# A change to a kernel

A Trainium2 kernel in raw Bass for eight cores. Each change is traced through the code before it is run; then its result is given, and at the end why.

## The inputs

From the reference program:

~~~python
D_MODEL = 1024
BATCH = 4
SEQ = 8192
DEPTH = 1
N_MEM = 256
HEAD_DIM = 64
N_ATTN_HEADS = 8
N_MEM_HEADS = 4
POOL_WINDOWS = (2, 4, 8, 16)
N_POOL_GROUPS = 4
POOL_GROUP_DIM = 64
D_ATTN = N_ATTN_HEADS * HEAD_DIM
D_POOL = N_POOL_GROUPS * POOL_GROUP_DIM
D_XMEM = N_MEM_HEADS * HEAD_DIM
D_MIX = D_ATTN + D_POOL + D_XMEM
D_IN = 3 * D_ATTN + D_POOL + D_XMEM
DILATED = ((128, 1), (512, 4), (2048, 16))
BLK = 128
D_FF = 4 * D_MODEL
EPS = 1e-6
kernel_name = 'hymba_dilated_pool_memory_layer'
def setup_inputs(seed: int = 0) -> dict:
    key = jax.random.key(seed)
    ks = jax.random.split(key, 13)
    def nrm(k, shape, fan_in):
        return jax.random.normal(k, shape, jnp.float32) * (fan_in ** -0.5)
    def gain(k, shape):
        return 1.0 + 0.1 * jax.random.normal(k, shape, jnp.float32)
    return {
        'x': jax.random.normal(ks[0], (BATCH, SEQ, D_MODEL), jnp.float32),
        'mem': jax.random.normal(ks[1], (BATCH, N_MEM, D_MODEL), jnp.float32),
        'g_mix': gain(ks[2], (DEPTH, D_MODEL)),
        'w_in': nrm(ks[3], (DEPTH, D_MODEL, D_IN), D_MODEL),
        'g_mem': gain(ks[4], (DEPTH, D_MODEL)),
        'w_mem_kv': nrm(ks[5], (DEPTH, D_MODEL, 2 * D_XMEM), D_MODEL),
        'w_pool': nrm(ks[6], (DEPTH, N_POOL_GROUPS, POOL_GROUP_DIM, POOL_GROUP_DIM), POOL_GROUP_DIM),
        'pool_scale': gain(ks[7], (DEPTH, D_POOL)),
        'w_out': nrm(ks[8], (DEPTH, D_MIX, D_MODEL), D_MIX),
        'g_ffn': gain(ks[9], (DEPTH, D_MODEL)),
        'w_ff1': nrm(ks[10], (DEPTH, D_MODEL, D_FF), D_MODEL),
        'w_ff2': nrm(ks[11], (DEPTH, D_FF, D_MODEL), D_FF),
        'g_final': gain(ks[12], (D_MODEL,)),
    }
~~~

## The kernel

This version passes the check below. Parts that the changes do not touch are left out, as marked.

~~~python
import numpy as np
from contextlib import ExitStack
import concourse.bass as bass
import concourse.mybir as mybir
from concourse.bass_utils import run_bass_kernel_spmd
F32 = mybir.dt.float32
BF16 = mybir.dt.bfloat16
AF = mybir.ActivationFunctionType
ALU = mybir.AluOpType
D = 1024
SEQ = 8192
NB = 4
TOK = 512
NHALO = 4
NOWN = 8
EPS = 1e-6
NRING = 3
KSLOTS = 5
P_V, P_K, P_Q, P_UM = 0, 1, 2, 3
P_WOUT = 4
# ... lines 21 to 24 left out
G_MIX, G_FFN, G_FIN, G_MEM = 0, 1, 2, 3
class Buf:
    __slots__ = ("name", "w", "r")
    def __init__(self, name):
        self.name = name
        self.w = None
        self.r = []
class DmaSem:
    __slots__ = ("sem", "val")
    def __init__(self, sem):
        self.sem = sem
        self.val = 0
class Tracker:
    def __init__(self, nc, es):
        self.nc = nc
        self.eng = {"pe": nc.tensor, "act": nc.scalar, "dve": nc.vector,
                    "pool": nc.gpsimd, "sp": nc.sync}
        self.sem = {k: es.enter_context(nc.semaphore("sem_" + k)) for k in self.eng}
        self.cnt = {k: 0 for k in self.eng}
        self.waited = {}
        self.nwaits = 0
        self.ninst = {k: 0 for k in self.eng}
    def wait(self, e, tok):
        if tok is None:
            return
        sem, val, prod = tok
        if prod == "pe" and e == "pe":
            return
        key = (e, id(sem))
        if self.waited.get(key, 0) >= val:
            return
        self.waited[key] = val
        self.eng[e].wait_ge(sem, val)
        self.nwaits += 1
    def _pre(self, e, reads, writes):
        for b in reads:
            self.wait(e, b.w)
        for b in writes:
            self.wait(e, b.w)
            for t in b.r:
                self.wait(e, t)
# ... lines 66 to 71 left out
    def op(self, e, fn, reads=(), writes=(), mark=True):
        self._pre(e, reads, writes)
        ins = fn()
        self.ninst[e] += 1
        if mark:
            self.cnt[e] += 1
            ins.then_inc(self.sem[e], 1)
            tok = (self.sem[e], self.cnt[e], e)
        else:
            tok = (self.sem[e], self.cnt[e] + 1, e)
        self._post(tok, reads, writes)
        return tok
    def dma(self, e, dsem, out, in_, reads=(), writes=(), **kw):
        self._pre(e, reads, writes)
        ins = self.eng[e].dma_start(out=out, in_=in_, **kw)
        self.ninst[e] += 1
        dsem.val += 16
        ins.then_inc(dsem.sem, 16)
        tok = (dsem.sem, dsem.val, "dma")
        self._post(tok, reads, writes)
        return tok
def build_nc(n_own=NOWN, races=False):
    nc = bass.Bass("TRN2", target_bir_lowering=False, **(dict(detect_race_conditions=True) if races else {}))
    NT = NHALO + n_own
    def din(name, shape, dtype=F32):
        return nc.dram_tensor(name, shape, dtype, kind="ExternalInput").ap()
    xh = din("xh", [NHALO + NOWN, 128, 8, TOK])
# ... lines 99 to 101 left out
    gcol = din("gcol", [128, 4, 8])
# ... lines 103 to 105 left out
    csm = din("csm", [128, 8])
    cpc = din("cpc", [128, 2, 16])
    outd = nc.dram_tensor("out", [NOWN, 128, 8, TOK], F32, kind="ExternalOutput").ap()
    sc = nc.dram_tensor("wscratch", [NPIECES, 128, 4096], BF16).ap()
    vs = nc.dram_tensor("vscratch", [2, TOK, 768], BF16).ap()
    with ExitStack() as es:
        T = Tracker(nc, es)
        def sb(name, shape, dtype):
            return es.enter_context(nc.sbuf_tensor(name, shape, dtype))
        def psum(name, shape, dtype):
            return es.enter_context(nc.psum_tensor(name, shape, dtype))
        def dsem(name):
            return DmaSem(es.enter_context(nc.semaphore(name)))
        def bufs(name, n):
            return [Buf(f"{name}{i}") for i in range(n)]
        ring = [sb(f"ring{i}", [128, 4096], BF16) for i in range(NRING)]
        b_ring = bufs("ring", NRING)
        ring_sem = [dsem(f"ringsem{i}") for i in range(NRING)]
        cast_sem = [dsem(f"castsem{i}") for i in range(NRING)]
        wb_sem = [dsem(f"wbsem{i}") for i in range(NRING)]
        KT = sb("KT", [128, 4, KSLOTS * TOK], BF16)
        b_KT = bufs("KT", KSLOTS)
        Vd1 = sb("Vd1", [128, 5, 4 * 192], BF16)
        b_Vd1 = bufs("Vd1_", 5)
        Vd4 = sb("Vd4", [128, KSLOTS, 4, 4 * 192], BF16)
        b_Vd4 = bufs("Vd4_", KSLOTS)
# ... lines 132 to 135 left out
        U = sb("U", [128, 2, 16 + TOK], F32)
        b_U = Buf("U")
# ... lines 138 to 140 left out
        b_dT = Buf("dT")
        yT = sb("yT", [128, 8, TOK], BF16)
        b_yT = bufs("yT", 8)
# ... lines 144 to 146 left out
        X = [sb(f"X{i}", [128, 8, TOK], F32) for i in range(2)]
        b_X = [bufs(f"X{i}_", 8) for i in range(2)]
        x_sem = {q: [[dsem(f"xsem_{q}{i}_{h}") for h in range(2)] for i in range(3)] for q in ("sp", "pool")}
        out_sem = [[dsem(f"osem{i}_{h}") for h in range(2)] for i in range(2)]
# ... lines 151 to 158 left out
        def xbuf(j):
            return (1, 0, 2, 1, 0, 1)[j] if j <= NHALO + 1 else (j + 1) % 2
        NPB = 4
        Pbuf = [sb(f"P{i}", [128, 2, TOK], BF16) for i in range(NPB)]
        b_P = bufs("P", NPB)
        den = sb("den", [128, TOK], F32)
        val = sb("val", [128, TOK], F32)
        b_den, b_val = bufs("den", 2), bufs("val", 2)
        sq = [sb(f"sq{i}", [128, TOK], F32) for i in range(2)]
        b_sq = bufs("sq", 2)
        acc = [sb(f"acc{i}", [128, TOK], F32) for i in range(2)]
# ... lines 170 to 176 stand in the diff
        wpool = sb("wpool", [128, 2, 128], BF16)
        b_wp = Buf("wpool")
        gc = sb("gc", [128, 4, 8], F32)
        csm_t = sb("csm_t", [128, 8], F32)
        cpc_t = sb("cpc_t", [128, 2, 16], F32)
        b_g = Buf("g")
        ones = sb("ones", [128, 128], F32)
        b_ones = Buf("ones")
        mm = [psum(f"mm{i}", [128, 512], F32) for i in range(2)]
        b_mm = bufs("mm", 2)
        scb = [psum(f"sc{i}", [128, 2, 512], F32) for i in range(2)]
# ... lines 188 to 194 stand in the diff
        vsr_sem = {q: [dsem(f"vsr_{q}{i}") for i in range(2)] for q in ("sp", "pool")}
        vsr1_sem = dsem("vsrnat")
# ... lines 197 to 205 stand in the diff
        T.op("dve", lambda: nc.vector.memset(U[:], 0.0), writes=[b_U])
        T.op("dve", lambda: nc.vector.memset(vmA[:], 1.0), writes=[b_vm])
        def load_x(q, i, src):
            for h in range(2):
                T.dma(q, x_sem[q][i][h], X[i][:, 4 * h:4 * h + 4, :], src[:, 4 * h:4 * h + 4, :],
                      writes=b_X[i][4 * h:4 * h + 4])
        def cast_piece(q_, dsem_, dst, b_dst, idx, wb=None):
            T.dma("pool", dsem_, dst, wall[idx], writes=b_dst)
# ... lines 214 to 219 left out
        q_sem, kvm_sem, mem_sem, c_sem = dsem("qsem"), dsem("kvmsem"), dsem("memsem"), dsem("csem")
        qwb_sem = dsem("qwbsem")
        memf = yT[:].rearrange("p a t -> p (a t)").bitcast(F32).rearrange("p (k t) -> p k t", k=8)
        SLOT = {P_V: 0, P_UM: 1, P_K: 2}
        def load_w(pi):
            T.dma("pool", cast_sem[SLOT[pi]], ring[SLOT[pi]][:], wall[pi], writes=[b_ring[SLOT[pi]]])
        xq_sem = [[dsem(f"xq{i}_{h}") for h in range(4)] for i in range(2)]
        vq_sem, kq_sem = [dsem(f"stv{i}") for i in range(4)], [dsem(f"stk{i}") for i in range(4)]
# ... lines 228 to 231 left out
        st_V = [(flat[:, 0:1024], b_Vd4[3:4]), (flat[:, 1024:2048], b_Vd4[3:5]), (flat[:, 2048:3072], b_Vd4[4:5]),
                (y_st[:, 0:1024], b_yT[0:4])]
        st_K = [(y_st[:, 1024:2048], b_yT[4:8]), (e16_st[:, 0:1024], [b_E16]), (e16_st[:, 1024:2048], [b_E16]),
                (e1_st[:, 0:1024], [b_E])]
        b_stV, b_stK = bufs("stV", 4), bufs("stK", 4)
        b_wq = {P_V: bufs("wqV", 4), P_K: bufs("wqK", 4)}
        def load_quarters(i, src):
            for h in range(4):
                T.dma("sp", xq_sem[i][h], X[i][:, 2 * h:2 * h + 2, :], src[:, 2 * h:2 * h + 2, :],
                      writes=b_X[i][2 * h:2 * h + 2])
        def stage_w(pi, st_, b_st, sems):
            for h in range(4):
                T.dma("sp", sems[h], st_[h][0], wall[pi][:, 1024 * h:1024 * h + 1024], writes=[b_st[h]])
        def cast_w(pi, st_, b_st, h, e):
            out = ring[SLOT[pi]][:, 1024 * h:1024 * h + 1024]
            if e == "act":
                tok = T.op("act", lambda: nc.scalar.copy(out=out, in_=st_[h][0]), reads=[b_st[h]], writes=[b_wq[pi][h]])
            else:
                tok = T.op("dve", lambda: nc.vector.tensor_copy(out=out, in_=st_[h][0]), reads=[b_st[h]],
                           writes=[b_wq[pi][h]])
            for b_ in st_[h][1]:
                b_.r = b_.r + [tok]
            b_ring[SLOT[pi]].w = tok
        def prefill4(s_):
# ... lines 256 to 277 stand in the diff
        def load_q():
            T.dma("pool", q_sem, aT_lo, wall[P_Q], writes=b_aT[0:8] + b_X[2])
        def const_loads():
            T.dma("pool", c_sem, wpool[:], cwpool, writes=[b_wp])
            T.dma("pool", c_sem, E1[:], cE1, writes=[b_E])
            T.dma("pool", c_sem, E16[:], cE16, writes=[b_E16])
            b_wp.w = b_E.w = b_E16.w
        def write_back(pi):
            if pi == P_Q:
                T.dma("sp", qwb_sem, sc[pi], aT_lo, reads=b_aT[0:8], writes=[b_scp[pi]])
            else:
                s_ = SLOT[pi]
                T.dma("sp", wb_sem[s_], sc[pi], ring[s_][:], reads=[b_ring[s_]], writes=[b_scp[pi]])
# ... lines 291 to 303 left out
        def ring_issue():
# ... lines 305 to 309 left out
            if idx in done:
                T.dma("sp", ring_sem[s], ring[s][:], sc[idx], reads=[b_scp[idx]], writes=[b_ring[s]])
                return
            T.dma("pool", cast_sem[s], ring[s][:], wall[idx], writes=[b_ring[s]])
            if turn.get(idx, 0) == j - NHALO:
                done.add(idx)
                T.dma("sp", wb_sem[s], sc[idx], ring[s][:], reads=[b_ring[s]], writes=[b_scp[idx]])
# ... lines 317 to 325 left out
        def next_mm():
            i = cnt["mm"] % 2
            cnt["mm"] += 1
            return mm[i], b_mm[i]
        def mm_ops(out_ap, b_out, trip, lo=0, hi=None):
            n = len(trip)
            hi = n if hi is None else hi
            for i in range(lo, hi):
                l, r, rd = trip[i]
                T.op("pe", lambda: nc.tensor.matmul(out_ap, lhsT=l, rhs=r, start=(i == 0), stop=(i == n - 1)),
                     reads=rd, writes=[b_out], mark=(i == n - 1))
        def evac(e, out, in_, reads, writes):
            if e == "act":
                T.op("act", lambda: nc.scalar.copy(out=out, in_=in_), reads=reads, writes=writes)
            else:
                T.op("dve", lambda: nc.vector.tensor_copy(out=out, in_=in_), reads=reads, writes=writes)
        class LN:
# ... lines 343 to 349 stand in the diff
                cnt["sq"] += 1
                s_, bs_ = self.sq[i][0][:, 0:self.n], self.sq[i][1]
                T.op("act", lambda: nc.scalar.activation(out=s_, in_=self.x3[:, k, :], func=AF.Square),
                     reads=[self.b_x[k]], writes=[bs_])
                if k == 0:
# ... lines 355 to 363 left out
            def stat(self):
                m_, bm_ = next_mm()
                mm_ops(m_[:, 0:self.n], bm_, [(ones[:], self.acc, [b_ones] + self.b_acc)])
                self.rstd(m_, bm_)
            def rstd(self, m_, bm_):
                T.op("act", lambda: nc.scalar.activation(out=self.acc, in_=m_[:, 0:self.n], func=AF.Ln, bias=EPS),
                     reads=[bm_], writes=self.b_acc)
                T.op("act", lambda: nc.scalar.activation(out=self.acc, in_=self.acc, func=AF.Exp, scale=-0.5),
                     reads=self.b_acc, writes=self.b_acc)
            def gain(self, k, in_place=False):
                g_ = gc[:, self.gi, k:k + 1]
# ... lines 375 to 385 stand in the diff
                     reads=self.b_acc, writes=[self.b_x[k]])
            def norm(self, k):
# ... lines 388 to 394 stand in the diff
            return hT, b_hT
        def stage_A(j):
            h3, bh = hbuf(j)
# ... lines 398 to 404 stand in the diff
            slot = j % KSLOTS
            groups = []
            st = {}
            def take(name, pi):
                if j <= NHALO + 1 and pi == P_Q:
                    st[name] = (aT_lo.rearrange("p (k c) -> p k c", k=8), b_aT[0:8])
                elif j <= NHALO + 1:
                    s = SLOT[pi]
                    st[name] = (ring[s][:].rearrange("p (k c) -> p k c", k=8), [b_ring[s]])
                else:
                    piece, b_ = ring_take(pi)
                    st[name] = (piece[:].rearrange("p (k c) -> p k c", k=8), [b_])
            def sweep(trips, outs, q):
                for k in (2 * q, 2 * q + 1):
# ... lines 419 to 437 stand in the diff
                        take("u", P_UM)
                    pk, bp = st["u"]
                    sweep([[(pk[:, k, ol * 128:(ol + 1) * 128], h3[:, k, :], bp + [bh[k]]) for k in range(8)]
                           for ol in range(4)], SC_EARLY, q)
                    if q == 3:
                        for ol in range(4):
                            fevac(P_UM, ol, *SC_EARLY[ol])
# ... lines 445 to 456 left out
                def f():
                    for h_ in hs:
                        h_()
                return f
            def vhalves(b, last):
                def one():
                    if b == 0:
                        take("v", P_V)
                    pk, bp = st["v"]
                    return ([(h_tok(b, k), pk[:, k, :], bp + [bh[k]]) for k in range(8)],)
# ... lines 467 to 473 stand in the diff
                    dst, bd = vt[:, b, :], [b_vt[b]]
                    bd[0].r = bd[0].r + [t_ for a_ in b_aT[8:16] for t_ in a_.r]
                else:
# ... lines 477 to 484 stand in the diff
                    w_ = vsw_sem[vq][b]
                    T.dma(vq, w_, vs[j % 2][b * 128:(b + 1) * 128, :], dst,
                          reads=bd, writes=[b_vs[j % 2]] if b == 0 else [])
                    toks.append((w_.sem, w_.val, "dma"))
                if last:
                    if j > NHALO:
                        ring_issue()
                    if NHALO - 1 <= j <= NHALO:
                        read_v()
            def read_v():
                for t_ in toks:
                    T.wait(vq, t_)
                T.dma(vq, vsr_sem[vq][j % 2], Vd4[:, slot, :, :].rearrange("p r e -> p (r e)"),
                      vs[j % 2].rearrange("(c r) e -> c (r e)", r=4), reads=[b_vs[j % 2]], writes=[b_Vd4[slot]])
                if j == NHALO + 1:
                    for a_ in b_aT[8:16]:
                        a_.r = a_.r + toks
                    T.dma(vq, vsr1_sem, Vd1[:, 0:4, :], vs[j % 2].rearrange("(b p) e -> p b e", p=128),
                          reads=[b_vs[j % 2]], writes=b_Vd1[0:4])
            toks = []
            vq = "sp" if j <= NHALO + 1 else "pool"
            def fhalves(name, pi, ol, last):
                def one():
                    if name not in st:
                        take(name, pi)
                    pk, bp = st[name]
                    return ([(pk[:, k, ol * 128:(ol + 1) * 128], h3[:, k, :], bp + [bh[k]]) for k in range(8)],)
                def out(m_, bm_):
                    fevac(pi, ol, m_[:], bm_)
                    if last and own and not (j == NHALO or (j == NHALO + 1 and pi == P_Q)):
                        ring_issue()
# ... lines 516 to 531 stand in the diff
                elif pi == P_Q:
                    evac("act", Q[:, ol, :].rearrange("p (r c) -> p r c", r=4),
                         m_.rearrange("p (c r) -> p r c", r=4), [bm_], [b_Q[ol]])
                elif ol < 2:
                    evac("act" if j == NHALO else "dve", U[:, ol, 16:16 + TOK], m_, [bm_], [b_U])
# ... lines 537 to 543 stand in the diff
                under += [h_ for ol in range(4) for h_ in fhalves("k", P_K, ol, ol == 3)]
                under += [h_ for ol in range(2) for h_ in fhalves("q", P_Q, ol, False)]
                return under, [fgroup("q", P_Q, ol, ol == 3) for ol in range(2, 4)], read_v
# ... lines 547 to 559 stand in the diff
            for mp in range(2):
                for kc in range(2):
                    batches.append(dict(
                        qk=[(0, 4, kmT[:, mp, kc * 128:(kc + 1) * 128], QM[:, mp, :])], qk_reads=[b_km, b_QM[mp]],
                        mask=None, pv=[(0, 4, vmA[:, kc, :], None)], v0=mp * 192, pv_reads=[b_vm],
# ... lines 565 to 594 left out
        def front(bt):
            si, pi = cnt["sc"] % 2, cnt["P"] % NPB
            cnt["sc"] += 1
            cnt["P"] += 1
            s_, bs_, P_, bP_ = scb[si], b_sc[si], Pbuf[pi], b_P[pi]
# ... lines 600 to 619 left out
        def back(bt):
            P_, bP_ = bt["P"]
            n = len(bt["pv"])
            for hh in range(2):
                v0 = bt["v0"] + 64 * hh
                for i, (sec, ns, l, oo) in enumerate(bt["pv"]):
# ... lines 626 to 631 left out
                    elif oo is not None:
                        o_ = o_[:, 128 * oo[1]:128 * oo[1] + 128]
# ... lines 634 to 639 left out
            ch = bt["post"]
# ... lines 641 to 650 left out
        def pool_steps(j):
# ... lines 652 to 656 left out
            def add(out, in0, in1, rd, wr):
                ops.append(lambda: T.op("dve", lambda: nc.vector.tensor_tensor(out=out, in0=in0, in1=in1, op=ALU.add),
                                        reads=rd, writes=wr))
            for ch in range(2):
# ... lines 661 to 676 left out
                for s_, bs_, p0 in halves:
                    ops.append(lambda s_=s_, bs_=bs_, p0=p0, ch=ch, Uc=Uc, inv=inv: T.op(
                        "dve", lambda: nc.vector.scalar_tensor_tensor(
                            out=dT[p0:p0 + 64, ch, :].rearrange("p (r c) -> p r c", r=4),
# ... lines 681 to 687 stand in the diff
                cnt["sc"] += 1
                for ch in range(2):
                    mm_ops(s_[:, ch, :], bs_, [(wpool[:, ch, :], dT[:, ch, :], [b_wp, b_dT])])
# ... lines 691 to 697 stand in the diff
            T.op("dve", lambda: nc.vector.tensor_copy(out=U[:, :, 0:16], in_=U[:, :, TOK:TOK + 16]),
                 reads=[b_U], writes=[b_U])
        KORD = [6, 7, 4, 5, 0, 1, 2, 3]
        def stage_I(j):
            xi, bxi = X[j % 2], b_X[j % 2]
            st = {}
            def group(d):
                def f():
                    if d % 4 == 0:
                        piece, b_ = ring_take(P_WOUT + d // 4)
                        st["p"] = (piece[:].rearrange("p (k c) -> p k c", k=8), b_)
                    pk, bp = st["p"]
                    m_, bm_ = next_mm()
                    c0 = (d % 4) * 128
                    mm_ops(m_[:], bm_, [(pk[:, k, c0:c0 + 128], yT[:, k, :], [bp, b_yT[k]]) for k in KORD])
                    T.op("dve", lambda: nc.vector.tensor_tensor(out=xi[:, d, :], in0=xi[:, d, :], in1=m_[:], op=ALU.add),
                         reads=[bm_], writes=[bxi[d]])
                    if d % 4 == 3:
                        ring_issue()
                return f
            return [group(d) for d in range(8)]
        def load_last():
            dst = hT[:].rearrange("p a t -> p (a t)")
            if P_FF2 + 7 in done:
                T.dma("sp", last_sem[0], dst, sc[P_FF2 + 7], reads=[b_scp[P_FF2 + 7]], writes=b_hT)
            else:
                T.dma("pool", kvm_sem, dst, wall[P_FF2 + 7], writes=b_hT)
        PARTS = [(0, 256), (256, 384), (384, 512)]
        b_last = [bufs(f"last{i}_", 8) for i in range(len(PARTS))]
        def stage_K(j, late=None, parts=None):
            xi, bxi = X[j % 2], b_X[j % 2]
            groups = []
            st = {}
# ... lines 731 to 738 left out
            def ff1(f_):
                def f():
                    release()
                    if f_ % 4 == 0:
                        piece, b_ = ring_take(P_FF1 + f_ // 4)
# ... lines 744 to 813 left out
        def store(j, h):
            i = j % 2
            T.dma("pool", out_sem[i][h], outd[j - NHALO][:, 4 * h:4 * h + 4, :], X[i][:, 4 * h:4 * h + 4, :],
                  reads=b_X[i][4 * h:4 * h + 4])
        def run(groups, side):
            side = sorted(side, key=lambda t: t[0])
            p = 0
            for s, g in enumerate(groups):
                while p < len(side) and side[p][0] <= s:
                    side[p][1]()
                    p += 1
                g()
            while p < len(side):
                side[p][1]()
                p += 1
# ... lines 829 to 866 left out
        def mem_groups():
            pk = aT_hi.rearrange("p (k c) -> p k c", k=8)
# ... lines 869 to 873 left out
            ln = LN(memf, b_yT, G_MEM, MemOut(), b_mT, (val, b_val), n=256, early=True)
# ... lines 875 to 879 left out
            def vgroup(kc):
                m_, bm_ = next_mm()
                mm_ops(m_[:, 0:256], bm_, [(mT[k][:, kc * 128:(kc + 1) * 128], pk[:, k, 256:512], b_aT[8:16] + [b_mT[k]])
                                           for k in range(8)])
                evac("dve", vmA[:, kc, :].rearrange("p (c s d) -> p c s d", c=2, s=3)[:, :, 0::2, :],
                     m_[:, 0:256].rearrange("p (c s d) -> p c s d", c=2, s=2), [bm_], [b_vm])
            return ln, [lambda: kgroup(0), lambda: kgroup(1), lambda: vgroup(0), lambda: vgroup(1)]
        lns = [stage_A(j) for j in range(NHALO + 2)]
        def squares(ln, at, d, lo=0, hi=8):
# ... lines 889 to 967 stand in the diff
        side = [(8, lambda: [T.wait("sp", (T.sem["pe"], T.cnt["pe"], "pe"))]
                 + [write_back(p_) for p_ in (P_V, P_K, P_UM, P_Q)])]
        side += ln_side(mln, 0, 0.3, 4, 4.2, 0.3)
        if two:
            side += ln_side(lns[j + 1], 7, 0.5, 15.8, 16, 0.5)
        pst = pool_steps(j)
        side += [(5.5 + 0.6 * i_, f) for i_, f in enumerate(pst[:-1])] + [(16.5, pst[-1])]
        run(stage_B(j)[0] + mg, side)
# ... lines 976 to 981 stand in the diff
        else:
            for _ in range(3):
                ring_issue()
            att_over(j, [])
            tail = []
        fin = None
        last_sem = [dsem(f"lastsem{k}") for k in range(8)]
        for j in range(NHALO, NT):
            last = j + 1 == NT
# ... lines 991 to 993 left out
            groups = stage_I(j) + (tail if first else [] if last else nb[0])
# ... lines 995 to 997 left out
            if last:
                side = [(d + 1.2, lambda d=d: ln2.gain(d)) for d in range(8)]
                side += [(d + 1.5, lambda d=d: ln2.square(d)) for d in range(8)]
            else:
                side = [(d + 2, lambda d=d: ln2.square(d)) for d in range(8)]
# ... lines 1003 to 1012 left out
            side = [] if last else [(50 + 2 * d + 0.5, lambda d=d: fin.square(d)) for d in range(8)]
# ... lines 1014 to 1021 left out
            if last:
# ... lines 1023 to 1030 left out
                for i, (lo, hi) in enumerate(PARTS):
# ... lines 1032 to 1036 left out
                    def put(n_, k, i=i, lo=lo, hi=hi):
                        T.dma("sp" if n_ % 2 == 0 or i + 1 < len(PARTS) else "act", last_sem[k], outd[n_own - 1][:, k, lo:hi], xl[:, k, lo:hi],
# ... lines 1039 to 1058 left out
        for d_ in last_sem:
            nc.sync.wait_ge(d_.sem, d_.val)
        for i in range(2):
            for h in range(2):
                nc.sync.wait_ge(out_sem[i][h].sem, out_sem[i][h].val)
        for d_ in wb_sem + [qwb_sem]:
            nc.sync.wait_ge(d_.sem, d_.val)
# ... lines 1066 to 1104 left out
    gcol = np.stack([f(g).reshape(8, 128).T for g in (g_mix[0], g_ffn[0], g_final, g_mem[0])], axis=1)
# ... lines 1106 to 1120 left out
    for ch in range(2):
# ... lines 1122 to 1128 left out
    for core in range(8):
        b, half = core // 2, core % 2
        xh = np.zeros(((NHALO + NOWN) * TOK, D), np.float32)
# ... lines 1132 to 1135 left out
        csm = np.zeros((128, 8), np.float32)
        csm[:, 0] = float(half)
        cpc = np.ones((128, 2, 16), np.float32)
        for ch in range(2):
# ... lines 1140 to 1147 left out
        m.update(xh=_feature_major(xh, False), xr=_feature_major(xh[NHALO * TOK:], True),
                 memd=np.ascontiguousarray(mem[b].reshape(256, 8, 128).transpose(2, 1, 0)), csm=csm, cpc=cpc)
# ... lines 1150 to 1160 left out
    for core in range(8):
# ... lines 1162 to 1164 left out
~~~

## The check

Each version is built for the chip and then run in the instruction-level simulator with its race detector on. The run must end, and the outputs must be finite and agree with the reference within bounds. A version can fail by a data race, a semaphore race, a deadlock, NaN or inf, wrong values, a read of memory that it has not written, or a refusal by the build. The simulator fills memory that was never written with NaN and refuses most reads of bytes that still belong to an earlier tile.

## Change 1, to the kernel above

~~~diff
--- before.py
+++ after.py
@@ -170,7 +170,8 @@
         b_acc = bufs("acc", 2)
         ACC = [(acc[i], [b_acc[i]]) for i in range(2)]
         SQ = [(sq[i], b_sq[i]) for i in range(2)]
-        SQ_EARLY = SQ + [(Pbuf[i][:].rearrange("p h t -> p (h t)").bitcast(F32), b_P[i]) for i in range(2)]
+        SQ_HALO = SQ + [(Pbuf[i][:].rearrange("p h t -> p (h t)").bitcast(F32), b_P[i]) for i in range(NPB)]
+        SQ_EARLY = SQ_HALO[0:4]
         kmT = sb("kmT", [128, 2, 256], BF16)
         vmA = sb("vmA", [128, 2, 2 * 192], BF16)
         b_km, b_vm = Buf("km"), Buf("vm")
@@ -188,7 +189,14 @@
         b_sc = bufs("sc", 2)
         ob = [psum(f"ob{i}", [128, 512], F32) for i in range(2)]
         b_ob = bufs("ob", 2)
-        SC_EARLY = [(scb[i // 2][:, i % 2, :], b_sc[i // 2]) for i in range(4)]
+        b_half = bufs("schalf", 4)
+        SC_EARLY = [(scb[i // 2][:, i % 2, :], b_half[i]) for i in range(4)]
+        def join_halves():
+            for i in range(2):
+                for b_ in b_half[2 * i:2 * i + 2]:
+                    b_sc[i].r = b_sc[i].r + [t_ for t_ in [b_.w] + b_.r if t_ is not None]
+        colr = [sb(f"colr{i}", [128, 4], F32) for i in range(2)]
+        b_colr = bufs("colr", 2)
         b_scp = bufs("scp", NPIECES)
         b_vs = bufs("vs", 2)
         vsw_sem = {q: [dsem(f"vsw_{q}{i}") for i in range(4)] for q in ("sp", "pool")}
@@ -197,9 +205,9 @@
         hv_col = csm_t[:, 0:1]
         cnt = dict(mm=0, sq=0, sc=0, P=0, rt=0)
         g_sem = dsem("gsem")
-        for t_, d_ in ((gc, gcol), (csm_t, csm), (cpc_t, cpc)):
-            T.dma("act", g_sem, t_[:], d_)
-        b_g.w = (g_sem.sem, g_sem.val, "dma")
+        b_gc, b_csm = Buf("gc"), Buf("csm")
+        T.dma("act", dsem("gcsem"), gc[:], gcol, writes=[b_gc])
+        T.dma("act", dsem("csmsem"), csm_t[:], csm, writes=[b_csm])
         T.op("dve", lambda: nc.vector.memset(ones[:], 1.0 / D), writes=[b_ones])
         T.op("act", lambda: nc.scalar.activation(out=sq[0][:, 0:1], in_=ones[:, 0:1], func=AF.Square),
              reads=[b_ones], writes=[b_sq[0]])
@@ -256,22 +264,22 @@
             for r in range(4):
                 T.op("pool", lambda: nc.gpsimd.tensor_copy(
                     out=Vd4[:, s_, r, :].rearrange("p (c s d) -> p c s d", c=4, s=3)[:, :, 1, :],
-                    in_=hv_col.unsqueeze(1).to_broadcast([128, 4, 64])), reads=[b_g], writes=[b_Vd4[s_]])
+                    in_=hv_col.unsqueeze(1).to_broadcast([128, 4, 64])), reads=[b_csm], writes=[b_pre])
+        b_pre = Buf("prefill")
         load_quarters(xbuf(0), xh[0])
+        stage_w(P_K, st_K, b_stK, kq_sem)
         stage_w(P_V, st_V, b_stV, vq_sem)
         load_quarters(xbuf(1), xh[1])
-        stage_w(P_K, st_K, b_stK, kq_sem)
         load_x("sp", xbuf(2), xh[2])
-        prefill4(0)
-        T.wait("pool", b_stK[1].w)
-        load_w(P_UM)
-        prefill4(1)
-        prefill4(2)
+        T.dma("sp", g_sem, cpc_t[:], cpc)
+        b_g.w = (g_sem.sem, g_sem.val, "dma")
+        for i in range(3):
+            prefill4(i)
         for b in range(4):
             g = (4 * (NHALO - 1) + b) % 5
             T.op("pool", lambda: nc.gpsimd.tensor_copy(
                 out=Vd1[:, g, :].rearrange("p (c s d) -> p c s d", c=4, s=3)[:, :, 1, :],
-                in_=hv_col.unsqueeze(1).to_broadcast([128, 4, 64])), reads=[b_g], writes=[b_Vd1[g]])
+                in_=hv_col.unsqueeze(1).to_broadcast([128, 4, 64])), reads=[b_csm], writes=[b_pre])
         def mem_loads():
             T.dma("pool", mem_sem, memf, memd, writes=b_yT)
             T.dma("pool", kvm_sem, aT_hi, wall[P_KVM], writes=b_aT[8:16] + b_X[2])
@@ -343,7 +351,7 @@
             def __init__(self, x3, b_x, gi, out3, b_out, acc_, n=TOK, early=False):
                 self.x3, self.b_x, self.gi, self.out3, self.b_out, self.n = x3, b_x, gi, out3, b_out, n
                 self.acc, self.b_acc = acc_[0][:, 0:n], acc_[1]
-                self.sq = SQ_EARLY if early else SQ
+                self.sq = SQ_HALO if early == "halo" else SQ_EARLY if early else SQ
                 self.first = None
             def square(self, k):
                 i = cnt["sq"] % len(self.sq)
@@ -375,11 +383,11 @@
                 out, b_ = (self.x3, self.b_x) if in_place else (self.out3, self.b_out)
                 if in_place or k % 2 == 0:
                     T.op("act", lambda: nc.scalar.activation(out=out[:, k, :], in_=self.x3[:, k, :], func=AF.Copy, scale=g_),
-                         reads=[self.b_x[k], b_g], writes=[b_[k]])
+                         reads=[self.b_x[k], b_gc], writes=[b_[k]])
                 else:
                     T.op("dve", lambda: nc.vector.tensor_scalar(out=out[:, k, :], in0=self.x3[:, k, :], scalar1=g_,
                                                                 scalar2=None, op0=ALU.mult),
-                         reads=[self.b_x[k], b_g], writes=[b_[k]])
+                         reads=[self.b_x[k], b_gc], writes=[b_[k]])
             def scale(self, k):
                 e = "pool" if k in (2, 4, 7) else "dve"
                 T.op(e, lambda: T.eng[e].tensor_tensor(out=self.x3[:, k, :], in0=self.x3[:, k, :], in1=self.acc, op=ALU.mult),
@@ -388,7 +396,7 @@
                 T.op("dve", lambda: nc.vector.scalar_tensor_tensor(
                     out=self.out3[:, k, :], in0=self.x3[:, k, :], scalar=gc[:, self.gi, k:k + 1], in1=self.acc,
                     op0=ALU.mult, op1=ALU.mult),
-                    reads=[self.b_x[k], b_g] + self.b_acc, writes=[self.b_out[k]])
+                    reads=[self.b_x[k], b_gc] + self.b_acc, writes=[self.b_out[k]])
         def hbuf(j):
             if j <= NHALO + 1 and j % 2 == 1:
                 return h2T, b_h2T
@@ -398,7 +406,7 @@
             i = xbuf(j)
             if j > NHALO + 1:
                 return LN(X[i], b_X[i], G_MIX, h3, bh, ACC[0])
-            return LN(X[i], b_X[i], G_MIX, h3, bh, ACC[j % 2], early=True)
+            return LN(X[i], b_X[i], G_MIX, h3, bh, ACC[j % 2], early="halo" if j <= NHALO else True)
         def stage_B(j):
             own = j >= NHALO
             h3, bh = hbuf(j)
@@ -419,19 +427,7 @@
                     for trip, (o_, bo_) in zip(trips, outs):
                         mm_ops(o_, bo_, trip, k, k + 1)
             def h_tok(b, k):
-                if j < NHALO - 1:
-                    return h3[:, k, :].rearrange("p (a s) -> p a s", s=4)[:, :, b]
                 return h3[:, k, b * 128:(b + 1) * 128]
-            def vsweep(q):
-                def f():
-                    if q == 0:
-                        take("v", P_V)
-                    pk, bp = st["v"]
-                    sweep([[(h_tok(b, k), pk[:, k, :], ([b_wq[P_V][k // 2]] if j == 0 else bp) + [bh[k]])
-                            for k in range(8)] for b in range(4)], SC_EARLY, q)
-                return f
-            def vsweep_out(b, e="act"):
-                vevac(b, b == 3, *SC_EARLY[b], e=e)
             def usweep(q):
                 def f():
                     if q == 0:
@@ -467,7 +463,7 @@
                 return halves(one, lambda m_, bm_: vevac(b, last, m_[:], bm_))
             def vgroup(b, last):
                 return both(vhalves(b, last))
-            def vevac(b, last, m_, bm_, e="act"):
+            def vevac(b, last, m_, bm_, col=None):
                 if j < NHALO - 1:
                     dst, bd = Vd4[:, slot, b, :], [b_Vd4[slot]]
                 elif j == NHALO + 1:
@@ -477,8 +473,13 @@
                     g = (4 * j + b) % 5
                     dst, bd = Vd1[:, g, :], [b_Vd1[g]]
                 d4 = dst.rearrange("p (c s d) -> p c s d", c=4, s=3)
-                evac("dve" if j == NHALO + 1 else e, d4[:, :, 0::2, :],
-                     m_.rearrange("p (c s d) -> p c s d", c=4, s=2), [bm_], bd)
+                m4 = m_.rearrange("p (c s d) -> p c s d", c=4, s=2)
+                if col is not None:
+                    c_, bc_ = col
+                    T.op("act", lambda: nc.scalar.activation(out=d4[:, :, 0::2, :], in_=m4, func=AF.Copy,
+                                                             scale=c_[:, b:b + 1]), reads=[bm_, bc_], writes=bd)
+                else:
+                    evac("dve" if j == NHALO + 1 else "act", d4[:, :, 0::2, :], m4, [bm_], bd)
                 if NHALO <= j <= NHALO + 1:
                     T.op("dve", lambda: nc.vector.memset(d4[:, :, 1, :], 1.0), writes=bd)
                 if j >= NHALO - 1:
@@ -516,16 +517,6 @@
                 return halves(one, out)
             def fgroup(name, pi, ol, last):
                 return both(fhalves(name, pi, ol, last))
-            def margin(ol):
-                def f():
-                    if ol == 0:
-                        take("u", P_UM)
-                    pk, bp = st["u"]
-                    m_, bm_ = next_mm()
-                    mm_ops(m_[:, 0:16], bm_, [(pk[:, k, ol * 128:(ol + 1) * 128], h3[:, k, TOK - 16:TOK], bp + [bh[k]])
-                                              for k in range(8)])
-                    evac("dve", U[:, ol, 0:16], m_[:, 0:16], [bm_], [b_U])
-                return f
             def fevac(pi, ol, m_, bm_):
                 if pi == P_K:
                     evac("dve" if j > NHALO else "act", KT[:, ol, slot * TOK:(slot + 1) * TOK], m_, [bm_], [b_KT[slot]])
@@ -537,7 +528,9 @@
                 else:
                     evac("dve" if j == NHALO + 1 else "act", QM[:, ol - 2, :].rearrange("p (r c) -> p r c", r=4),
                          m_.rearrange("p (c r) -> p r c", r=4), [bm_], [b_QM[ol - 2]])
-            groups += [vsweep(q) for q in range(4)] if j < NHALO else [vgroup(b, b == 3) for b in range(4)]
+            if j < NHALO:
+                return vevac
+            groups += [vgroup(b, b == 3) for b in range(4)]
             if j == NHALO + 1:
                 under = [h_ for b in range(4) for h_ in vhalves(b, b == 3)]
                 under += [h_ for ol in range(4) for h_ in fhalves("u", P_UM, ol, ol == 3)]
@@ -547,13 +540,76 @@
             if j == NHALO:
                 groups = [usweep(q) for q in range(4)] + groups
             groups += [fgroup("k", P_K, ol, ol == 3) for ol in range(4)]
-            if own:
-                groups += [fgroup("q", P_Q, ol, ol == 3) for ol in range(4)]
-                if j > NHALO:
-                    groups += [fgroup("u", P_UM, ol, ol == 3) for ol in range(4)]
-            elif j == NHALO - 1:
-                groups += [margin(ol) for ol in range(2)]
-            return groups, (vsweep_out if j < NHALO else read_v)
+            groups += [fgroup("q", P_Q, ol, ol == 3) for ol in range(4)]
+            if j > NHALO:
+                groups += [fgroup("u", P_UM, ol, ol == 3) for ol in range(4)]
+            return groups, read_v
+        class Halo:
+            def __init__(self, j):
+                self.j, self.ln = j, lns[j]
+                self.h3, self.bh = hbuf(j)
+                self.vevac = stage_B(j)
+                self.vb = [(ob[0][:], b_ob[0]), (ob[1][:], b_ob[1]), (mm[1][:], b_mm[1]), (mm[0][:], b_mm[0])]
+                self.col = (colr[j % 2], b_colr[j % 2])
+            def chunk(self, k):
+                if self.j < NHALO:
+                    self.ln.gain(k)
+                self.ln.square(k)
+            def w(self, pi, k):
+                s_ = SLOT[pi]
+                return (ring[s_][:].rearrange("p (k c) -> p k c", k=8)[:, k, :],
+                        [b_wq[pi][k // 2] if self.j == 0 and pi != P_UM else b_ring[s_]])
+            def tok(self, t_, b):
+                if self.j < NHALO - 1:
+                    return t_.rearrange("p (a s) -> p a s", s=4)[:, :, b]
+                return t_[:, b * 128:(b + 1) * 128]
+            def one(self, o_, bo_, k, l, r, rd):
+                T.op("pe", lambda: nc.tensor.matmul(o_, lhsT=l, rhs=r, start=(k == 0), stop=(k == 7)),
+                     reads=rd + [self.bh[k]], writes=[bo_], mark=(k == 7))
+            def ksweep(self, q):
+                for k in (2 * q, 2 * q + 1):
+                    w_, bw = self.w(P_K, k)
+                    for ol in range(4):
+                        self.one(*SC_EARLY[ol], k, w_[:, ol * 128:(ol + 1) * 128], self.h3[:, k, :], bw)
+            def vpart(self, ks, bs):
+                for k in ks:
+                    w_, bw = self.w(P_V, k)
+                    for b in bs:
+                        self.one(*self.vb[b], k, self.tok(self.h3[:, k, :], b), w_, bw)
+            def vsweep(self, q):
+                self.vpart((2 * q, 2 * q + 1), range(3))
+            def vrest(self):
+                self.vpart(range(8), (3,))
+            def stat(self, o_, bo_):
+                mm_ops(o_, bo_, [(ones[:], self.ln.acc, [b_ones] + self.ln.b_acc)])
+                self.ln.rstd(o_, bo_)
+            def kout(self, ol):
+                o_, bo_ = SC_EARLY[ol]
+                T.op("dve", lambda: nc.vector.tensor_tensor(out=KT[:, ol, self.j * TOK:(self.j + 1) * TOK], in0=self.ln.acc,
+                                                            in1=o_, op=ALU.mult),
+                     reads=self.ln.b_acc + [bo_], writes=[b_KT[self.j]])
+            def column(self):
+                o_, bo_ = SC_EARLY[0]
+                for b in range(4):
+                    T.op("pe", lambda: nc.tensor.matmul(o_[:, b:b + 1], lhsT=self.tok(self.ln.acc, b), rhs=ones[:, 0:1],
+                                                        start=True, stop=True),
+                         reads=self.ln.b_acc + [b_ones], writes=[bo_], mark=(b == 3))
+                c_, bc_ = self.col
+                T.op("act", lambda: nc.scalar.activation(out=c_[:], in_=o_[:, 0:4], func=AF.Copy, scale=D / 128.0),
+                     reads=[bo_], writes=[bc_])
+            def vout(self, b):
+                self.vevac(b, b == 3, *self.vb[b], col=self.col)
+            def margin(self):
+                o_, bo_ = SC_EARLY[1]
+                for ol in range(2):
+                    for k in range(8):
+                        w_, bw = self.w(P_UM, k)
+                        self.one(o_[:, 16 * ol:16 * ol + 16], bo_, k, w_[:, ol * 128:(ol + 1) * 128],
+                                 self.h3[:, k, TOK - 16:TOK], bw)
+                for ol in range(2):
+                    T.op("dve", lambda: nc.vector.tensor_tensor(out=U[:, ol, 0:16], in0=self.ln.acc[:, TOK - 16:TOK],
+                                                                in1=o_[:, 16 * ol:16 * ol + 16], op=ALU.mult),
+                         reads=self.ln.b_acc + [bo_], writes=[b_U])
         def att_batches(j):
             batches = []
             cur, prv = j % KSLOTS, (j - 1) % KSLOTS
@@ -681,7 +737,7 @@
                             in0=s_[p0:p0 + 64, 16:W].rearrange("p (c r) -> p r c", r=4), scalar=inv[p0:p0 + 64, :],
                             in1=Uc[p0:p0 + 64, 16:W].rearrange("p (c r) -> p r c", r=4),
                             op0=ALU.mult, op1=ALU.subtract),
-                        reads=[bs_, b_U, b_g], writes=[b_dT]))
+                        reads=[bs_, b_U, b_csm], writes=[b_dT]))
             ops.append(u_margin)
             def maps():
                 s_, bs_ = scb[cnt["sc"] % 2], b_sc[cnt["sc"] % 2]
@@ -691,7 +747,7 @@
                 for ch in range(2):
                     T.op("act", lambda: nc.scalar.activation(out=yT[:, 4 + ch, :], in_=s_[:, ch, :], func=AF.Copy,
                                                              scale=csm_t[:, 1 + ch:2 + ch]),
-                         reads=[bs_, b_g], writes=[b_yT[4 + ch]])
+                         reads=[bs_, b_csm], writes=[b_yT[4 + ch]])
             ops.append(maps)
             return ops
         def u_margin():
@@ -889,79 +945,82 @@
             return [(at + d * (k - lo), lambda k=k: ln.square(k)) for k in range(lo, hi)]
         def norms(ln, at, d):
             return [(at + d * k, lambda k=k: ln.norm(k)) for k in range(8)]
-        ln = lns[0]
-        m_, bm_ = next_mm()
-        for h in range(4):
-            (sa, ba), (sb_, bb) = [(t_[:, 0:TOK], b_) for t_, b_ in SQ_EARLY[2 * (h % 2):2 * (h % 2) + 2]]
-            T.op("act", lambda: nc.scalar.activation(out=sa, in_=ln.x3[:, 2 * h, :], func=AF.Square),
-                 reads=[ln.b_x[2 * h]], writes=[ba])
-            if h < 3:
-                T.op("act", lambda: nc.scalar.activation(out=sb_, in_=ln.x3[:, 2 * h + 1, :], func=AF.Square),
-                     reads=[ln.b_x[2 * h + 1]], writes=[bb])
-            else:
-                T.op("dve", lambda: nc.vector.tensor_tensor(out=sb_, in0=ln.x3[:, 2 * h + 1, :],
-                                                            in1=ln.x3[:, 2 * h + 1, :], op=ALU.mult),
-                     reads=[ln.b_x[2 * h + 1]], writes=[bb])
-            T.op("dve", lambda: nc.vector.tensor_tensor(out=sa, in0=sa, in1=sb_, op=ALU.add), reads=[bb], writes=[ba])
-            T.op("pe", lambda: nc.tensor.matmul(m_[:], lhsT=ones[:], rhs=sa, start=(h == 0), stop=(h == 3)),
-                 reads=[b_ones, ba], writes=[bm_])
-        ln.rstd(m_[:], bm_)
-        cast_w(P_V, st_V, b_stV, 0, "dve")
+        H = [Halo(j) for j in range(NHALO)]
+        M0 = (mm[0][:], b_mm[0])
+        t0 = H[0]
+        for k in range(8):
+            t0.chunk(k)
+        load_x("sp", xbuf(3), xh[3])
+        for q in range(4):
+            cast_w(P_K, st_K, b_stK, q, "act")
+            if q == 3:
+                t0.stat(*M0)
+            t0.ksweep(q)
+        cast_w(P_V, st_V, b_stV, 0, "act")
         cast_w(P_V, st_V, b_stV, 1, "dve")
-        cast_w(P_V, st_V, b_stV, 2, "act")
-        cast_w(P_V, st_V, b_stV, 3, "act")
-        g0, out0 = stage_B(0)
+        for ol in range(4):
+            t0.kout(ol)
+        for q in (2, 3):
+            cast_w(P_V, st_V, b_stV, q, "act")
         for q in range(4):
-            ln.norm(2 * q)
-            ln.norm(2 * q + 1)
-            g0[q]()
-        load_x("sp", xbuf(3), xh[3])
-        ln = lns[1]
-        for k in range(8):
-            ln.square(k)
-        out0(0)
-        out0(1)
-        ln.stat()
-        out0(2)
-        out0(3, "dve")
-        g1, out1 = stage_B(1)
-        for h in range(4):
-            cast_w(P_K, st_K, b_stK, h, "act")
-        for q in range(4):
-            ln.norm(2 * q)
-            ln.norm(2 * q + 1)
-            g1[q]()
+            t0.vsweep(q)
+        H[1].chunk(0)
+        H[1].chunk(1)
+        t0.column()
+        t0.vrest()
+        for b in range(2):
+            t0.vout(b)
+        H[1].chunk(2)
+        H[1].chunk(3)
+        for b in range(2, 4):
+            t0.vout(b)
+        for k in range(4, 8):
+            H[1].chunk(k)
         load_x("sp", xbuf(4), xh[4])
-        ln = lns[2]
-        sq2 = [lambda k=k: ln.square(k) for k in range(8)]
-        for f in sq2[0:3]:
-            f()
-        for ol in range(4):
-            g0[4 + ol]()
-            for f in sq2[3 + 2 * ol:5 + 2 * ol]:
-                f()
-        g1[4]()
-        ln.stat()
-        for k in range(8):
-            ln.norm(k)
-        out1(0)
-        out1(1)
-        g1[5]()
-        out1(2)
-        out1(3)
-        g1[6]()
-        g1[7]()
-        load_q()
-        mem_loads()
-        const_loads()
-        for j in range(2, NHALO):
-            ln = lns[j + 1]
-            side = squares(ln, 0, 0.4) + [(3.3, ln.stat)] + norms(ln, 4.4, 0.3)
-            groups, v_out = stage_B(j)
-            side += [(5.01 + (b // 2), lambda b=b, v_out=v_out: v_out(b)) for b in range(4)]
-            run(groups, side)
-            if j == NHALO - 1 and n_own > 1:
-                load_x("sp", xbuf(5), xh[5])
+        T.wait("pool", b_X[xbuf(4)][7].w)
+        load_w(P_UM)
+        for j in range(1, NHALO):
+            t, nx = H[j], lns[j + 1] if j + 1 == NHALO else H[j + 1]
+            chunk = nx.square if j + 1 == NHALO else nx.chunk
+            early = 8 if j + 1 == NHALO else 4
+            if j > 1:
+                for b in range(4):
+                    H[j - 1].vout(b)
+            for k in range(2):
+                chunk(k)
+            for q in range(3):
+                t.ksweep(q)
+            t.stat(*M0)
+            t.ksweep(3)
+            for k in range(2, early):
+                chunk(k)
+            for ol in range(4):
+                t.kout(ol)
+            for q in range(2):
+                t.vsweep(q)
+            if j + 1 == NHALO:
+                o_, bo_ = SC_EARLY[2]
+                mm_ops(o_, bo_, [(ones[:], nx.acc, [b_ones] + nx.b_acc)])
+                nx.rstd(o_, bo_)
+            for q in range(2, 4):
+                t.vsweep(q)
+            for k in range(early, 8):
+                chunk(k)
+            t.column()
+            if j + 1 == NHALO:
+                t.margin()
+                for k in range(8):
+                    nx.norm(k)
+            t.vrest()
+            if j == 1:
+                load_q()
+                mem_loads()
+                const_loads()
+        if n_own > 1:
+            T.wait("sp", b_ring[SLOT[P_UM]].w)
+            load_x("sp", xbuf(5), xh[5])
+        for b in range(4):
+            H[NHALO - 1].vout(b)
         j = NHALO
         two = n_own > 1
         mln, mg = mem_groups()
@@ -976,6 +1035,8 @@
         load_x("pool", j % 2, xr[0])
         if j + 2 < NT:
             load_x("pool", (j + 1) % 2, xh[j + 2])
+        join_halves()
+        T.wait("pe", b_pre.w)
         if two:
             under, tail, read_v2 = stage_B(j + 1)
             att_over(j, under)
~~~

### Trace

1. Hunks in order.
- `SQ_HALO`: six square buffers (`sq0,1`, `Pbuf0..3` as fp32); `SQ_EARLY` is its first four.
- `SC_EARLY` moves from `b_sc` to four `b_half` trackers, one per bank; `join_halves`; `colr[0,1]` [128,4].
- `gc`, `csm_t` get their own semaphores and `b_gc`, `b_csm`.
- Prefills write `b_pre` in place of `b_Vd4[s_]`/`b_Vd1[g]`; K is staged before V; `cpc` loads on sp; `load_w(P_UM)` moves.
- `LN`: buffer choice, `b_gc` reads.
- `vsweep`, `margin` removed; `vevac` gains `col`; `stage_B` returns `vevac` for halo tiles.
- Class `Halo`: banks `ob0, ob1, mm1, mm0`, `SC_EARLY`.
- Pool steps read `b_csm`.
- New prologue; `join_halves()` and `T.wait("pe", b_pre.w)`.

2. Constants. `gc` has DMA token (gcsem,16), read through `b_gc` in `gain` and `norm`. `csm_t` is read through `b_csm` by prefills, `maps` and the `inv` op. `b_g.w` = (gsem,16) covers `cpc_t` alone. The line defining `inv` and the `cpc_t` readers are left out. `b_pre` is bound before `prefill4(i)` is called, so the name resolves.

3. Arithmetic of the deferred norm. `gain` writes h = g·x, the matmul gives g·x·W, and `kout` multiplies by `acc` = rstd, which is replicated over partitions by the `ones` matmul. `column`: out[t] = sum over 128 partitions of rstd[t]/1024 = rstd/8, and `scale=D / 128.0` = 8 restores it. `tok(acc, b)` matches `tok(h3, b)`, so token order agrees with the V rows. `KT` slot `self.j` equals `j % 5` for j<4.

4. `column` issues four `start=True, stop=True` matmuls into one bank. The Trainium skill, PSUM — Partial Sum Buffer, states that `first_mm` clears bits and not data; nothing accumulates afterwards, so columns 0..3 survive. In `margin` group ol=0 ends before ol=1 starts. Each `kout` has one PSUM input.

5. Do unmarked tokens deadlock? An unmarked matmul carries cnt+1, met by the next marked PE op. Tile 0: `ksweep(0..2)` are unmarked; `cast_w(P_K,…,q)` writes `b_wq[q]`, not yet read by PE, so ACT does not wait on them. `stat` at q=3 is marked and needs only `acc` from DVE. For j≥1, `ksweep(0..2)` then `stat`, then `rstd` on ACT waits on the stat mark. In j=3 `nx.rstd` waits on the marked stat in `SC_EARLY[2]`. No cycle forms.

6. Do early marks release buffers too soon? `Buf.r` keeps the newest token of each semaphore and `_pre` waits on each. `h3` chunk 7 is last read by `vrest` k=7, marked; chunks 0..6 get cnt+1, which is that mark. `chunk(0), chunk(1)` of tile j+1 at the loop top write the buffer of tile j−1, whose `vrest` has been issued. ACT (k=0) and DVE (k=1) wait on that mark through `bh[k].r`.

7. Bank mm0. `t.stat(*M0)` writes it after `vout(3)` of the previous tile (ACT read, in `b_mm[0].r`); `vrest` writes after `rstd` read it. For tile 0, `vout(2,3)` precede the loop. `ob0/ob1/mm1` are rewritten by `vsweep` after `vout` likewise. `colr[j%2]` is read by `H[j-1].vout` before tile j+1 rewrites it.

8. `acc[j%2]`. In iteration j, `chunk(1)` of tile j+1 writes `acc[(j+1)%2]`, last read by `column` of tile j−1 on PE (reads `b_acc`). For j=3, `lns[4]` uses acc0 while `margin` reads acc1. Covered by `reads=self.ln.b_acc`.

9. X buffers: xbuf = 1,0,2,1,0,1. `xh[3]` loads into X1 after tile 0's gains and squares; `xh[4]` into X0 after all of tile 1's chunks; `xh[5]` into X1 after tile 3's chunks, all issued in j=2. `load_q` writes `b_X[2]` at the end of j=1, after chunks 4..7 of tile 2. Each is tracked through `b_X`.

10. Ring tokens. `b_ring[K].w` is ACT cast 3, and ACT's counter is in order. `b_ring[V].w` is ACT cast q=3; quarter 1 is cast on DVE. Tile 0 waits on `b_wq[P_V][1]` for k=2,3, so PE has passed it before tile 1. `load_w(P_UM)` is issued before `margin` reads `b_ring[1]`.

11. Staging aliases. `st_V` lies over `Vd4` slots 3,4; `cast_w` appends its token to `b_Vd4[3:5].r`, and the writer `read_v` (j=3) waits on them. `st_K` tokens go to `b_yT`, `b_E16`, `b_E`, honoured by `mem_loads` and `const_loads`.

12. The `b_pre` change drops waits. Does any reader of the prefilled bytes lose its order? `vevac` for j<3 writes columns `0::2`, disjoint from index 1, so no wait is needed. PE attention reads are covered by `T.wait("pe", b_pre.w)`; consecutive prefills wait on each other through `b_pre.w`, so the last token covers all. A second reader exists: for j=3, `T.dma(vq, w_, vs[...], dst, reads=bd)` with `vq = "sp"` and `dst = Vd1[:, g, :]`, the full 768 columns, g = 12%5=2, 3, 4, 0. These include the `[:, :, 1, :]` columns that Pool prefilled. Before, `b_Vd1[g].w` held the Pool token, ACT's evac waited on it, and sp waited on ACT. Now `b_Vd1[g].w` is only the ACT token.

13. Is there another chain from Pool's prefill to sp? Pool's stream: 16 prefills, wait on (xsem sp, X0), `load_w(P_UM)`, `load_q`, and so on. The last prefill waited only on the fifteenth; nothing makes Pool wait on the sixteenth before it issues the UM DMA. `T.wait("sp", b_ring[SLOT[P_UM]].w)` orders sp after that DMA's completion, and PE (`margin`), then ACT (`vout(3)` after `vrest`) also follow it. Prefills 1..15 are complete before the DMA issues, since the sixteenth waited for them on Pool's queue: g=2,3,4 are ordered. The sixteenth is g=0. The Trainium skill, GPSIMD Engine Reference, warns that consecutive Pool instructions are no barrier and that completion gates only what waits on the semaphore. The DMA following in queue order therefore gives no completion guarantee for the g=0 write.

14. Does anything wait on (sem_pool,16) earlier? `load_q`, `mem_loads`, `const_loads` wait on ACT, DVE and DMA tokens. `T.wait("pe", b_pre.w)` stands after `H[3].vout(3)`, which issues the DMA reading `Vd1[:, 0, :]`. `scale` uses Pool but is not called in the printed prologue. So the Pool write to `Vd1[:,0]` index 1 and the sp DMA read in `vout(3)` have no semaphore between them. In time they are far apart, so values would be right; the order is missing all the same.

15. Later places. At j=4 DVE `memset(d4[:, :, 1, :])` writes g = 1,2,3,4; g=1 was never prefilled and g=2..4 are ordered by step 13. `usweep` at j=4 uses `b_half`, waiting on `margin`, `column` and `rstd` reads. `maps` is the last pool step of j=4 and uses `b_sc` before `join_halves`: PE writes `scb` after `usweep` evacs by ACT of U and QM; `dT` depends on `b_U`, and later PE groups wait on ACT's K evacs on `mm`, which count above them. ACT reading `scb` follows PE. That closes transitively.

16. Weighing. No build, deadlock or value fault was found. The one open item is the untracked sixteenth prefill against the sp DMA of `Vd1[:, 0, :]`, closed only by Pool queue order into the UM DMA. If the detector treats a DMA issue as following earlier Pool instructions' completion, the run passes; by the semaphores printed, the pair is unordered on every schedule. The forecast is a data race.

Verdict before the run: it fails with a data race (chance of passing: 40 in 100).

### Result

The version failed with a data race.

~~~text
RaceCondition: Single-core race (core 0)
READ(Vd1) without proper synchronization with prior op WRITE(Vd1) which is Pool instruction #20, but this READ is only synchronized with Pool instructions through #19. The current op is SDMA packets on HWDGE queue of SP (qSPDynamicHW) engines 0,1,2,3,4,5,6,7,8,9,10,11,12,13,14,15 (#28 on engine 0).
Prior Instruction I-100 :  PL TensorCopy out=[dt.bfloat16@Vd1_set+64:[[3840, 128], [192, 4], [1, 64]]] in=[dt.float32@csm_t_set:[[8, 128], [0, 4], [0, 64]]]  update:S[sem_pool]++1
Current Instruction I-886 :  SP DMACopy out=[dt.bfloat16@vscratch_set+688128:[[768, 128], [1, 768]]] in=[dt.bfloat16@Vd1_set:[[3840, 128], [1, 768]]] queue=qSPDynamicHW mode=Copy oob_is_err=True cce_op=AluOpType.bypass single_packet=False ant_dge_precooked=True  update:S[vsw_sp3]+=16
~~~

## Trying a fix

Steps 12 to 14 found it. I-100, Pool #20, is the sixteenth prefill, on g=0; I-886 is the sp read in `vout(3)` (393216 + 294912 = 688128, `vsw_sp3`). The read knows Pool only through #19, so sp needs `b_pre.w`; one wait before the four `vout` calls covers every prefilled group.

~~~diff
--- before.py
+++ after.py
@@ -1020,4 +1020,5 @@
             T.wait("sp", b_ring[SLOT[P_UM]].w)
             load_x("sp", xbuf(5), xh[5])
+        T.wait("sp", b_pre.w)
         for b in range(4):
             H[NHALO - 1].vout(b)
~~~

The wait asks `sem_pool` for 16, which only the prefills raise, and these need nothing but `csm_t`; no cycle can form. All four sp reads of `Vd1` at j=3, and the later sp writes over `Vd1` and `Vd4`, then follow the prefills. What remains is a second fault behind the first: a left-out reader of `gc`, `csm_t` or `cpc_t`, or the pool step `maps`, which uses `b_sc` before `join_halves`. Step 15 finds the latter ordered, so a pass is likely. Chance of passing: 80 in 100.

The patched version passed the check.

The run confirms that one sp wait on `b_pre.w` closes the race; the patched version was not run on a chip. The patch cures the fault and keeps the change, giving up only sp's freedom to pass the last prefill. "which only the prefills raise" is false: `scale` can raise `sem_pool` too, but no printed prologue line calls it before this wait. "need nothing but `csm_t`" is false: each prefill also waits on its predecessor through `b_pre`.

## Why change 1 failed

In the kernel before the change, the prefill had `writes=[b_Vd1[g]]`, so ACT's evacuation waited on Pool and sp waited on ACT.

The rule, from the message: Pool queue order into a DMA does not prove the earlier copy complete. The Trainium skill, GPSIMD Engine Reference, agrees that a Pool instruction's completion gates only what waits on its semaphore. On a chip four tiles of work lie between the two accesses, so stale data is not shown (not run).

The trace in hindsight. Steps 12 to 14 decided the verdict and hold: they found the second reader of the prefilled columns and singled out g=0. Step 11 is wrong in one detail: only three quarters of `st_V` carry `b_Vd4` trackers; the fourth is `y_st[:, 0:1024]` with `b_yT[0:4]`, so its token goes to `b_yT`, which `mem_loads` honours. Also, `read_v` at j=3 writes only slot 3 of `Vd4`; slot 4 is written, and its tokens are waited for, by `read_v` at j=4. Step 7 names the wrong index: `H[j-1].vout` reads `colr[(j-1)%2]`, which is the buffer that tile j+1 rewrites; the order it claims stands. The doubt in step 16 is settled: the detector does not count a Pool DMA issue as completion of the preceding copy. Step 14's "(sem_pool,16)" counts the printed prefills, 12 + 4; the message numbers that copy #20, and the printed lines do not explain the offset of four. Steps 2 (`inv`, `cpc_t` readers) and 8 (where `square` first writes `acc`) rested on left-out lines; the patched version passes the check with them unchanged.

To carry over. When writes are moved from a buffer's own tracker to a shared one, list every later reader and writer of those bytes, whole-row DMAs included, and check for each that a wait or an explicit drain, direct or through a chain of other waits, orders it after the moved writes to the bytes it reads or writes. A DMA issued later on the Pool queue does not stand in for that wait where the moved writes are Pool compute instructions that Pool itself had neither waited for (directly or through a chain of other waits) nor drained before it issued the DMA.
